# A change to a kernel

A Trainium2 kernel in raw Bass. Each change is traced through the code before it is run; then its result is given, and at the end why.

## The inputs

From the reference program:

~~~python
D_MODEL = 1024
BATCH = 1
SEQ = 256
DEPTH = 1
GRID_W = 64
CTX_LEN = 256
N_BRANCH = 3
D_BR = D_MODEL // 2
HY_ORDER = 2
HY_BANDS = 16
HY_POS_DIM = 1 + 2 * HY_BANDS
HY_FILTER_HID = 64
HY_DECAY_SLOW = 3.07
HY_DECAY_FAST = 15.35
FN_GROUPS = 4
FN_GROUP_W = D_BR // FN_GROUPS
ML_HEADS = 4
ML_HD = D_BR // ML_HEADS
ML_CHUNK = 128
ML_FGATE_LO = 3.0
ML_FGATE_HI = 6.0
P_HY = 3 * D_BR
P_FN = D_BR
P_ML = 4 * D_BR
P_MLG = 4 * ML_HEADS
P_GATE = N_BRANCH * D_MODEL
OFF_FN = P_HY
OFF_ML = OFF_FN + P_FN
OFF_MLG = OFF_ML + P_ML
OFF_GATE = OFF_MLG + P_MLG
P_TOT = OFF_GATE + P_GATE
MOE_GROUPS = 4
MOE_PER_GROUP = 4
MOE_EXPERTS = MOE_GROUPS * MOE_PER_GROUP
MOE_TOPK = 2
EXPERT_HID = D_MODEL // 4
EPS = 1e-6
DEPTH_2 = 2
HEAD_DIM = 64
D_MIX = D_MODEL
A_HEADS = (3 * D_MIX) // (8 * HEAD_DIM)
A_WIDTH = A_HEADS * HEAD_DIM
IDX_HEADS = 4
IDX_DIM = HEAD_DIM
DSA_TOPK_MAX = 256
B_HEADS = D_MIX // (4 * HEAD_DIM)
B_QK_DIM = HEAD_DIM // 2
B_WIDTH = B_HEADS * HEAD_DIM
def setup_inputs(seed=0):
    out = dict(first_inputs(seed))
    for name, value in second_inputs(seed + 1).items():
        if name != "x":
            out[name + "_2"] = value
    return out
def setup_inputs(seed=0):
    import zlib
    import numpy as np
    out = dict(_drawn_inputs(seed))
    spreads = {}
    factors = {'norm1_w': 3.059,
     'norm2_w': 5.322,
     'hy_f_freq': 3.845,
     'ml_conv_b': 8.0,
     'ml_norm_w': 5.69,
     'moe_rg_b': 8.0,
     'moe_re_b': 8.0,
     'diff_lambda_2': 3.7,
     'diff_subln_2': 8.0,
     'g_attn_2': 6.464,
     'g_ffn_2': 5.451,
     'g_final_2': 5.578}
    for name, (base, spread) in spreads.items():
        noise = np.random.default_rng([zlib.crc32(name.encode()), seed]).standard_normal(out[name].shape)
        drawn = base * np.exp(spread * noise) if base else spread * noise
        out[name] = __import__('jax').numpy.asarray(drawn.astype(out[name].dtype))
    for name, factor in factors.items():
        out[name] = (out[name] * factor).astype(out[name].dtype)
    return out
~~~

## The kernel

This version passes the check below. Parts that the changes do not touch are left out, as marked.

~~~python
import math
from contextlib import ExitStack
import concourse.bass as bass
import numpy as np
from concourse import mybir
F32 = mybir.dt.float32
I32 = mybir.dt.int32
ALU = mybir.AluOpType
ACT = mybir.ActivationFunctionType
AX = mybir.AxisListType
P = 128
T = 256
NT = T // P
D = 1024
KD = D // P
DBR = D // 2
NBR = DBR // P
NH = 4
GW, GR = 64, T // 64
ML0 = 3 * DBR + DBR
MLG0 = ML0 + 4 * DBR
GATE0 = MLG0 + 16
E1, E1H = 16, D // 4
FF = 2816
CH = 256
NCH = FF // CH
E2 = 8
A_H, B_H, C_H, HD = 6, 4, 6, 64
O_QA, O_KA, O_VA, O_QI, O_KI, O_WI = 0, 384, 448, 512, 768, 832
O_QB, O_KB, O_VB, O_QC, O_KC, O_VC, D_IN = 836, 1092, 1348, 1604, 1988, 2372, 2756
TOPK = T // 4
EPS, SUB_EPS = 1e-6, 1e-5
MASKED = -1e30
TAKEN = -3e38
ROUND = 12582912.0
TWO_PI = (6.28125, 0.0019350051879882812, 3.019916150957033e-07)
PI = 3.1415925
NS = 3
SLOT = 6144
CONST = {}
# ... lines 41 to 46 left out
NCONST = _at
COLS = [("c", "c", 0, 8), ("c_ctx", "c_ctx", 0, 8), ("c_2", "c_2", 0, 8), ("n1", "norm1_w", 0, 8), ("n2", "norm2_w", 0, 8),
# ... lines 49 to 53 left out
COL = {}
_at = 0
for _n, _s, _r, _k in COLS:
    COL[_n] = _at
    _at += _k
NCOLB = -(-_at // P)
def shape_constants():
    blob = np.zeros((P, NCONST), np.float32)
    def put(name, a):
        o, w = CONST[name]
        blob[: a.shape[0], o:o + w] = a.reshape(a.shape[0], w)
    def rows(a):
        return a.reshape(NT, P, -1).transpose(1, 0, 2)
# ... lines 67 to 93 left out
    put("inv", np.tile(np.concatenate(inv).astype(np.float32), (P, 1)))
    return blob
G1 = E1 // 4
NA = 12
STAGES = ([("ada0", 4, 0)] + 4 * [("ada0", 1, 0), ("in1", 1, 0)]
# ... lines 99 to 102 left out
TURNS = {4: ((0, 1, 2, 1), (0, 2, 1)), NCH: (tuple(c % NS for c in range(NCH)), (2, 0, 1))}
def unit_plan():
    plan, n, used, full = {}, 0, [0] * NS, [0] * NS
    for at, (name, count, body) in enumerate(STAGES):
# ... lines 107 to 135 left out
PLAN = unit_plan()
START = {}
USED = {}
# ... lines 139 to 146 left out
ZQ, ZK, ZFN = 12, 16, 20
R_Z, R_KF, R_KC, R_V1, R_OG, R_VT, ARENA = 0, 6144, 10240, 11264, 13328, 14352, 15376
R_H3, R_SQ, R_PQ, R_DEC, R_W3, R_EXP, R_ROWS = 0, 4096, 8192, 8192, 10240, 12288, 14336
R_PJ, R_FM, R_SM, R_PT, R_IX, R_SEL = 0, 5512, 10376, 12424, 13448, 13960
R_SG, R_AT, R_YA, R_HE, R_SE, R_ST, R_YE, R_IOTA = 0, 512, 1024, 3072, 4096, 4352, 4608, 5632
FM_COLS = (0, 128, 256, 384, 320, 512, 640, 768, 704, 836, 964, 1092, 1220, 1604, 1732, 1860, 1988, 2116, 2244)
FM_QA, FM_KA, FM_QI, FM_KI, FM_QB, FM_KB, FM_QC, FM_KC = 0, (3, 4), 5, (7, 8), 9, 11, 13, 16
NFM = len(FM_COLS)
JOBS = [(br, h0, n, qb) for br, h0, n in (("B", 0, 4), ("B", 4, 4), ("C", 0, 4), ("C", 4, 2), ("A", 0, 4), ("A", 4, 2))
        for qb in range(NT)]
RMS = ("ctx", "x1", "x2", "final1", "a0", "f0", "a1", "f1", "final2")
TRS = ("ctx", "x1", "x2", "a0", "f0", "a1", "f1")
PAIRS, TILE = {4: (0, 2, 1, 3), 2: (0, 1)}, {4: 1, 2: 2}
LAM_INIT = [0.8 - 0.6 * math.exp(-0.3 * l) for l in range(2)]
def build(nc, A, blob_in, out):
    with ExitStack() as ctx:
        def sb(name, shape, dt=F32):
            return ctx.enter_context(nc.sbuf_tensor(name, shape, dt))
        sems = {}
        def sem(name):
            if name not in sems:
                sems[name] = ctx.enter_context(nc.semaphore(name))
            return sems[name]
        ring = sb("ring", [P, NS, SLOT])
        blob = sb("blob", [P, NCONST])
        colv = sb("colv", [P, NCOLB * P])
        x = sb("x", [P, NT, D])
        xn = sb("xn", [P, NT * D])
        hT = sb("hT", [P, KD, T])
        late = sb("late", [P, 2 * D])
        grow = sb("grow", [P, 2, D])
# ... lines 178 to 183 left out
        wmlg = sb("wmlg", [P, KD, 16])
# ... lines 185 to 204 left out
        dn = sb("dn", [P, 16])
# ... lines 206 to 216 left out
        ps = ctx.enter_context(nc.psum_tensor("ps", [P, 8, 512], F32))
        def const(name, n=P):
            o, w = CONST[name]
            return blob[0:n, o:o + w]
        def const2(name):
            return const(name).rearrange("p (b n) -> p b n", b=NT)
        def region(off, *shape):
            n = int(np.prod(shape))
            v = arena[:, off:off + n]
            if len(shape) == 1:
                return v
            names = "abcd"[:len(shape)]
            return v.rearrange(f"p ({' '.join(names)}) -> p {' '.join(names)}", **dict(zip(names, shape)))
        def col(name, k, n=1):
            return colv[:, COL[name] + k:COL[name] + k + n]
        ident = const("ident")
        vrows = region(R_ROWS, NCOLB, P)
        fw1 = region(R_ROWS + 512, 64)[0:33]
        fw2 = region(R_ROWS + 576, 64)[0:64]
        lamr = region(R_ROWS + 640, 2, 4, 32)
        gates = late[0:NH, :].rearrange("p (i d n) -> p i d n", i=2, d=2)
        z = region(R_Z, 24, T)
        kf = region(R_KF, 2, 2, 2 * DBR)
        kc = region(R_KC, NBR, T)
        v1 = region(R_V1, 4, NH, P + 1)
        og = region(R_OG, NT, DBR)
        vt = region(R_VT, NT, DBR)
        macc = region(R_KF, KD, T)
        sgm = region(R_KF + KD * T, 2, NBR, T)
        xn2 = xn[:, :].rearrange("p (b n) -> p b n", b=NT)
        hTc = late[:, :].rearrange("p (k n) -> p k n", k=KD)
        all_ps = ps[:, :, :].rearrange("p b n -> p (b n)")
        full = [sem(f"slot{s}_full") for s in range(NS)]
        used = sem("units_used")
        DMA3 = 48
        block = ctx.enter_context(nc.Block())
        @block.sync
        def _(sp):
            def enter(entry):
                s, free, _ = entry
                if free:
                    sp.wait_ge(used, free)
                return s
            def columns(s, src, width):
                dst = ring[:, s, 0:KD * width].rearrange("p (k n) -> p k n", k=KD)
                for a, b in ((0, 3), (3, 6), (6, 8)):
                    sp.dma_start(dst[:, a:b, :], src[a * P:b * P, :].rearrange("(k p) n -> p k n", p=P)).then_inc(full[s], 16)
            def chunk(s, wg, wu, wd):
                for i, w in enumerate((wg, wu)):
                    sp.dma_start(ring[:, s, i * 2048:(i + 1) * 2048].rearrange("p (k n) -> p k n", k=KD),
                                 w.rearrange("(k p) n -> p k n", p=P)).then_inc(full[s], 16)
                sp.dma_start(ring[:, s, 4096:SLOT].rearrange("p (k n) -> p k n", k=2),
                             wd.rearrange("(k p) n -> p k n", p=P)).then_inc(full[s], 16)
            def straight(name, j):
                s = enter(PLAN[name][0][j])
                h, c = slice(j * 512, (j + 1) * 512), slice(j * CH, (j + 1) * CH)
                if name == "ada0":
                    columns(s, A["ada_w"][0, :, h], 512)
# ... lines 275 to 289 left out
            def gate_and_branch(s, j):
                k, half = divmod(j, 2)
                src = A["w_in"][0, :, GATE0 + j * 512:GATE0 + (j + 1) * 512]
                dst = ring[:, s, 0:4096].rearrange("p (k n) -> p k n", k=KD)
                for a in (0, 4):
                    sp.dma_start(dst[:, a:a + 4, :],
                                 src[a * P:(a + 4) * P, :].rearrange("(k p) n -> p k n", p=P)).then_inc(full[s], 16)
                sp.dma_start(ring[:, s, 4096:SLOT].rearrange("p (k n) -> p k n", k=NBR),
                             A["w_branch"][0, k, :, half * 512:(half + 1) * 512].rearrange("(k p) n -> p k n", p=P)
                             ).then_inc(full[s], 16)
# ... lines 300 to 328 left out
        @block.gpsimd
        def _(pool):
            pool.dma_start(blob[:, :], blob_in).then_inc(sem("consts_in"), 16)
            for name, src, r0, n in COLS:
                a = A[src]
                flat = a.rearrange(" ".join("abcd"[:a.ndim]) + " -> (" + " ".join("abcd"[:a.ndim]) + ")") if a.ndim > 1 else a
                v = flat[r0 * P:(r0 + n) * P].rearrange("(r p) -> r p", p=P)
                at, done = COL[name], 0
                while done < n:
                    b, p = divmod(at + done, P)
                    m = min(n - done, P - p)
                    pool.dma_start(vrows[p:p + m, b, :], v[done:done + m, :]).then_inc(sem("cols_in"), 16)
                    done += m
            pool.dma_start(fw1[:, :], A["hy_f_w1"][0]).then_inc(sem("filter_in"), 16)
            pool.dma_start(fw2[:, :], A["hy_f_w2"][0]).then_inc(sem("filter_in"), 16)
            pool.dma_start(region(R_W3, 2048)[0:64, :], A["hy_f_w3"][0]).then_inc(sem("filter_in"), 16)
            for i, name in enumerate(("hy_f_b1", "hy_f_b2", "hy_f_freq")):
                pool.dma_start(fcol[:, i:i + 1], A[name][0].rearrange("(p a) -> p a", a=1), allow_slow_non_contiguous=True).then_inc(sem("filter_in"), 16)
            pool.dma_start(region(R_DEC, 2048), A["hy_decay"][0].rearrange("o d c -> (o d c)").partition_broadcast(P)
                           ).then_inc(sem("decay_in"), 16)
            pool.dma_start(hT[:, :, :].rearrange("p k n -> p (k n)").rearrange("p (b d) -> p b d", b=NT),
                           A["ctx"][0].rearrange("(b p) d -> p b d", p=P)).then_inc(sem("ctx_in"), 16)
            pool.dma_start(x[:, :, :], A["x"][0].rearrange("(b p) d -> p b d", p=P)).then_inc(sem("x_in"), 16)
            pool.dma_start(rowv[:, :], A["b_in"][0, ML0 + 2 * DBR:MLG0].partition_broadcast(P)).then_inc(sem("rows_in"), 16)
            pool.dma_start(mlnw[:, :], A["ml_norm_w"][0].partition_broadcast(P)).then_inc(sem("rows_in"), 16)
            pool.dma_start(gb[:, :], A["b_in"][0, MLG0:GATE0].rearrange("(g h) -> h g", h=NH), allow_slow_non_contiguous=True).then_inc(sem("rows_in"), 16)
            pool.dma_start(wmlg[:, :, :], A["w_in"][0, :, MLG0:GATE0].rearrange("(k p) n -> p k n", p=P)).then_inc(sem("rows_in"), 16)
            pool.dma_start(rb1[:, 0:4], A["moe_rg_b"][0].partition_broadcast(P)).then_inc(sem("rows_in"), 16)
            pool.dma_start(rb1[:, 4:20], A["moe_re_b"][0].partition_broadcast(P)).then_inc(sem("rows_in"), 16)
            pool.dma_start(rw1[:, :, 0:4], A["moe_rg_w"][0].rearrange("(k p) n -> p k n", p=P)).then_inc(sem("rows_in"), 16)
            pool.dma_start(rw1[:, :, 4:20], A["moe_re_w"][0].rearrange("(k p) n -> p k n", p=P)).then_inc(sem("rows_in"), 16)
            pool.dma_start(rw2[:, :, :], A["w_router_2"][0].rearrange("(k p) n -> p k n", p=P)).then_inc(sem("rows_in"), 16)
            pool.dma_start(subln[:, :, :].rearrange("p a b -> p (a b)"),
                           A["diff_subln_2"].rearrange("a b -> (a b)").partition_broadcast(P)).then_inc(sem("rows_in"), 16)
            pool.dma_start(lamr[:, :, :, :].rearrange("p a b c -> p (a b c)"),
                           A["diff_lambda_2"].rearrange("a b c -> (a b c)").partition_broadcast(P)).then_inc(sem("rows_in"), 16)
            pool.dma_start(posi[:, :], A["positions_2"][0].rearrange("(b p) -> p b", p=P), allow_slow_non_contiguous=True).then_inc(sem("rows_in"), 16)
            pool.wait_ge(sem("ml_gates"), 1)
            pool.dma_start(late[:, 0:D], A["norm_f_w"].partition_broadcast(P)).then_inc(sem("late_in"), 16)
            pool.dma_start(late[:, D:2 * D], A["g_final_2"].partition_broadcast(P)).then_inc(sem("late_in"), 16)
        N_COLS_IN = sum(1 + (COL[n] // P != (COL[n] + k - 1) // P) for n, _, _, k in COLS)
        N_ROWS_IN = 12
        @block.tensor
        def _(pe):
            mm = nc.tensor.matmul
            def unit(entry):
                s, _, n = entry
                pe.wait_ge(full[s], DMA3 * n)
                return s
            def w512(s, k, a=0, n=512, width=512):
                return ring[:, s, k * width + a:k * width + a + n]
            def ada(a, u, bank):
                pe.wait_ge(sem("ada_sum"), NA * a + u + 1)
                s = PLAN[f"ada{a}"][0][u][0]
                for i in range(2 if a == 0 and u < 4 else 1):
                    for m in range(4):
                        o = 64 * i + 4 * u + m
                        last = mm(ps[:, bank, o:o + 1], ring[:, s, 4096 + i * 512 + m * P:4096 + i * 512 + (m + 1) * P],
                                  const("ones")[:, 0:1], start=True, stop=True)
                last.then_inc(used, 1)
            def gate_rows(a):
                pe.wait_ge(sem("diag"), a + 1)
                for g in range(16):
                    last = mm(ps[:, 4 + g // 4, (g % 4) * P:(g % 4 + 1) * P], const("ones"), xn[:, g * P:(g + 1) * P],
                              start=True, stop=True)
                last.then_inc(sem("gaterow_mm"), 1)
# ... lines 395 to 401 left out
            pe.wait_ge(sem("filter_in"), 96)
            mm(ps[0:64, 1, 0:T], fw1[:, :], const("feats", 33), start=True, stop=True).then_inc(sem("filter_mm"), 1)
            pe.wait_ge(sem("filter_h"), 1)
            mm(ps[0:64, 2, 0:T], fw2[:, :], region(R_SQ + 512, T)[0:64, :], start=True, stop=True).then_inc(sem("filter_mm"), 1)
            pe.wait_ge(sem("filter_h"), 2)
            h2 = region(R_SQ + 768, T)
# ... lines 408 to 437 left out
            def turn(name):
                i = TRS.index(name)
                pe.wait_ge(sem("normed"), i + 1)
                for k in range(KD):
                    for b in range(NT):
                        last = nc.tensor.transpose(ps[:, 4 + k // 2, (k % 2) * T + b * P:(k % 2) * T + (b + 1) * P],
                                                   xn2[:, b, k * P:(k + 1) * P], ident)
                last.then_inc(sem("turned"), 1)
            def columns_by(s, src, bank, second=None):
                for m in range(4):
                    if m == 2 and second:
                        pe.wait_ge(*second)
                    for k in range(KD):
                        last = mm(ps[:, bank + m // 2, (m % 2) * T:(m % 2 + 1) * T], w512(s, k, m * P, P), src[:, k, :],
                                  start=k == 0, stop=k == KD - 1)
                return last
            def rows_by(s, src, bank, n=512, second=None):
                for b in range(NT):
                    if b and second:
                        pe.wait_ge(*second)
                    for k in range(KD):
                        last = mm(ps[:, bank + b, 0:n], src[:, k, b * P:(b + 1) * P], w512(s, k, 0, n, n),
                                  start=k == 0, stop=k == KD - 1)
                return last
# ... lines 462 to 466 left out
            for g in range(4):
                ada(0, 4 + g, 2 * g + 1)
                s = unit(entries[g])
                columns_by(s, hT, 2 * g, (sem("mod_in"), 2 + g)).then_inc(used, 1)
            s = unit(entries[4])
            pe.wait_ge(sem("z_in"), 1)
            columns_by(s, hT, 0).then_inc(sem("k_mm"), 1)
            pe.wait_ge(sem("z_in"), 2)
            columns_by(s, hTc, 2).then_inc(used, 1)
            pe.wait_ge(sem("z_in"), 3)
            ada(0, 8, 5)
            s = unit(entries[5])
            columns_by(s, hT, 4, (sem("mod_in"), 6)).then_inc(used, 1)
            s = unit(entries[6])
            pe.wait_ge(sem("z_in"), 4)
            rows_by(s, hT, 6).then_inc(sem("vo_mm"), 1)
            pe.wait_ge(sem("z_in"), 5)
            rows_by(s, hTc, 0).then_inc(used, 1)
            pe.wait_ge(sem("z_in"), 6)
            ada(0, 9, 3)
            s = unit(entries[7])
            rows_by(s, hT, 2, second=(sem("mod_in"), 7)).then_inc(used, 1)
            pe.wait_ge(sem("rows_in"), 16 * N_ROWS_IN)
            pe.wait_ge(sem("z_in"), 7)
            pe.wait_ge(sem("vo_in"), 1)
            for g in range(4):
                for i, src in enumerate((hTc, hT)):
                    for k in range(KD):
                        last = mm(ps[0:NH, 4 + g, i * T:(i + 1) * T], wmlg[:, k, g * NH:(g + 1) * NH], src[:, k, :],
                                  start=k == 0, stop=k == KD - 1)
            last.then_inc(sem("gates_mm"), 1)
            pe.wait_ge(sem("vo_in"), 3)
            for b in range(NT):
                for g in range(4):
                    last = mm(ps[:, 2 * b + g // 2, (g % 2) * T:(g % 2 + 1) * T], z[:, ZFN + g, b * P:(b + 1) * P], const("ccsc"),
                              start=True, stop=True)
            last.then_inc(sem("fnet_mm"), 1)
            pe.wait_ge(sem("fnet_in"), 1)
            pe.wait_ge(sem("vo_in"), 4)
            ab = xn[:, :].rearrange("p (b g n) -> p b g n", b=NT, g=4)
            for g in range(4):
                for i, (b, table) in enumerate((b, t) for b in range(NT) for t in range(2)):
                    last = mm(ps[:, 4 + g // 2, (g % 2) * T:(g % 2 + 1) * T], ab[:, b, g, table * P:(table + 1) * P],
                              const2(("cl", "sl")[table])[:, b, :], start=i == 0, stop=i == 3)
            last.then_inc(sem("fnet_mm"), 1)
            for o in range(2):
                pe.wait_ge(sem("hy_u"), o + 1)
                for b in range(NT):
                    for c in range(NBR):
                        last = nc.tensor.transpose(ps[:, b, c * P:(c + 1) * P], z[:, c, b * P:(b + 1) * P], ident)
                last.then_inc(sem("hy_t"), 1)
                pe.wait_ge(sem("hy_rows"), o + 1)
# ... lines 519 to 581 left out
            for j, entry in enumerate(PLAN["merge"][0]):
# ... lines 583 to 588 left out
                s = unit(entry)
                columns_by(s, hT, base).then_inc(sem("mg_mm"), 1)
                pe.wait_ge(sem("mod_in"), 10 + j)
                y0 = (0, ZFN, ZQ)[k]
# ... lines 593 to 598 left out
            def out_proj(name, src):
                for half, entry in enumerate(PLAN[name][0]):
                    if name == "out1":
                        ada(1, 9 + half, 4 + half)
                    s = unit(entry)
                    rows_by(s, src, 2 * half).then_inc(used, 1)
            def chunk_mm(s, n, first, last_, read, src=hT, cols=T, base=4):
                for hb in range(2):
                    pe.wait_ge(sem("act_ready"), n - 1 + hb)
# ... lines 608 to 636 left out
                def gather(j):
                    pe.wait_ge(ready, j + 1)
                    for k in range(KD):
                        for b in range(NT):
                            last = mm(ps[:, 2 + k // 4, (k % 4) * P:(k % 4 + 1) * P], xn2[:, b, k * P:(k + 1) * P], sel[:, b, :],
                                      start=b == 0, stop=b == NT - 1)
                    last.then_inc(g, 1)
                def place(j):
                    for b in range(NT):
                        nc.tensor.transpose(ps[:, 0, b * P:(b + 1) * P], sel[:, b, :], ident)
                    for b in range(NT):
                        last = mm(ps[:, 0, T:T + experts], sel[:, b, :], comb[:, b, bass.ds(j * experts, experts)],
                                  start=b == 0, stop=b == NT - 1)
                    last.then_inc(t, 1)
# ... lines 651 to 677 left out
            def router(rw, n, i):
                for b in range(NT):
                    for k in range(KD):
                        last = mm(ps[:, 3, b * 32:b * 32 + n], hT[:, k, b * P:(b + 1) * P], rw[:, k, :],
                                  start=k == 0, stop=k == KD - 1)
                last.then_inc(sem("router_mm"), 1)
# ... lines 684 to 691 left out
            for l in range(2):
# ... lines 693 to 695 left out
                for j, ((c, w), entry) in enumerate(zip(IN2_COLS, PLAN[f"in2_{l}"][0])):
# ... lines 697 to 699 left out
                    if j >= 4:
                        pe.wait_ge(sem("pj_in"), 6 * l + j - 3)
                    rows_by(s, hT, 2 * (j % 4), w).then_inc(used, 1)
                    if j == 0:
                        gate_rows(l + 1)
# ... lines 705 to 792 left out
        def _(act):
            ac = nc.scalar.activation
            def sqrt_of(i, width, src, dst):
                act.wait_ge(sem("ms"), i)
                ac(dst, src, ACT.Sqrt).then_inc(sem("std"), 1)
            act.wait_ge(sem("cols"), 1)
            ac(cact[:, :], col("c", 0, 24), ACT.Silu).then_inc(sem("c_act"), 1)
            for i in range(2):
                act.wait_ge(sem("filter_a"), i + 1)
# ... lines 802 to 819 left out
            for g, (dst, b0, bank) in enumerate(((z[:, 0:4], 0, 0), (z[:, 4:8], 4, 2), (z[:, 8:12], 8, 4), (z[:, 12:16], 16, 6),
# ... lines 821 to 825 left out
                for m in range(4):
                    last = ac(dst[:, m, :], ps[:, bank + m // 2, (m % 2) * T:(m % 2 + 1) * T], ACT.Identity, bias=col("bz", b0 + m))
                last.then_inc(sem("z_in"), 1)
            act.wait_ge(sem("conv_qk"), 1)
            ac(z[:, ZQ:ZQ + 8, :], z[:, ZQ:ZQ + 8, :], ACT.Silu)
            ac(kc, kc, ACT.Silu).then_inc(sem("ml_silu"), 1)
            act.wait_ge(sem("vo_in"), 3)
            ac(og, og, ACT.Sigmoid).then_inc(sem("o_gate"), 1)
            act.wait_ge(sem("fnet_mm"), 1)
            ac(xn[:, :], all_ps[:, 0:2048], ACT.Copy).then_inc(sem("fnet_in"), 1)
            act.wait_ge(sem("fnet_mm"), 2)
            ac(z[:, ZFN:ZFN + 4, :], ps[:, 4:6, :].rearrange("p b (a n) -> p (b a) n", a=2), ACT.Copy).then_inc(sem("fnet_in"), 1)
# ... lines 838 to 845 left out
            act.drain()
            ac(gm, gm, ACT.Ln, bias=1.0).then_inc(sem("ml_softplus"), 1)
            act.wait_ge(sem("ml_cols_mm"), 1)
            ac(en[:, :], ps[:, 1, 32:48], ACT.Exp, scale=-1.0).then_inc(sem("ml_cols"), 1)
# ... lines 850 to 854 left out
            act.wait_ge(sem("ml_t"), 1)
            ac(z[:, ZQ:ZQ + 4, :], ps[:, 2:4, :].rearrange("p b (a n) -> p (b a) n", a=2), ACT.Copy).then_inc(sem("ml_yT"), 1)
            for j in range(6):
                k, half = divmod(j, 2)
# ... lines 859 to 865 left out
            def chunk_silu(n, cols=T):
                for hb in range(2):
                    act.wait_ge(sem("gu_mm"), n - 1 + hb)
                    act.wait_ge(sem("act_ready"), n - 1 + hb)
                    ac(region(R_SG, 2, T)[:, hb, 0:cols], ps[:, hb, 0:cols], ACT.Silu).then_inc(sem("gate_silu"), 1)
            def moe_silu(i, units, hidden):
                act.wait_ge(sem("flag"), i + 1)
                over = act.value_load(flags[P - 1:P, i:i + 1], min_val=0, max_val=1)
                with act.If(over > 0):
                    with act.Fori(0, units) as c:
                        chunk_silu(c * 2 + hidden + 2)
                with act.Else():
                    with act.Fori(0, units) as c:
                        chunk_silu(c * 2 + hidden + 2, P)
                act.drain()
# ... lines 881 to 888 left out
            for l in range(2):
# ... lines 890 to 910 left out
                def exps(j):
                    _, _, n, qb = JOBS[j]
                    ns = (qb + 1) * P
                    act.wait_ge(sem("row_max"), len(JOBS) * l + j + 1)
                    for i in range(n):
                        last = ac(sm[:, j % 2, i, 0:ns], sm[:, j % 2, i, 0:ns], ACT.Exp, bias=amx[:, j % 2, i:i + 1],
                                  accum_out=asum[:, j % 2, i:i + 1])
                    last.then_inc(sem("exped"), 1)
# ... lines 919 to 931 left out
                act.wait_ge(sem("y_t"), l + 1)
                ac(hT[:, :, :], ps[:, 4:8, :].rearrange("p b (a n) -> p (b a) n", a=2), ACT.Copy).then_inc(sem("yT"), 1)
                sqrt_of(8 + 3 * l, 2, st[:, 0:2], std)
                if l == 0:
# ... lines 936 to 944 left out
        def _(dve):
            v = nc.vector
            fence = dve.drain
            def bc(ap, *shape):
                return ap.to_broadcast(list(shape))
            def reduce_angle(r, a, k):
                v.tensor_scalar(k, a, 1.0 / (2 * math.pi), ROUND, ALU.mult, ALU.add)
                fence()
                v.tensor_scalar(k, k, ROUND, None, ALU.subtract)
                fence()
                v.scalar_tensor_tensor(r, k, -TWO_PI[0], a, ALU.mult, ALU.add)
                fence()
                v.scalar_tensor_tensor(r, k, -TWO_PI[1], r, ALU.mult, ALU.add)
                fence()
                v.scalar_tensor_tensor(r, k, -TWO_PI[2], r, ALU.mult, ALU.add)
                fence()
                return v.tensor_scalar(r, r, PI, -PI, ALU.min, ALU.max)
            def ada_sum(a, u):
                s, _, n = PLAN[f"ada{a}"][0][u]
                dve.wait_ge(full[s], DMA3 * n)
                vectors = (0, 8) if a == 0 and u < 4 else (0,) if a == 0 else (16,)
                for k in range(KD):
                    if k:
                        fence()
                    for i, c in enumerate(vectors):
                        acc = ring[:, s, 4096 + i * 512:4096 + (i + 1) * 512]
                        w = ring[:, s, k * 512:(k + 1) * 512]
                        if k == 0:
                            last = v.tensor_scalar(acc, w, cact[:, c:c + 1], None, ALU.mult)
                        else:
                            last = v.scalar_tensor_tensor(acc, w, cact[:, c + k:c + k + 1], acc, ALU.mult, ALU.add)
                last.then_inc(sem("ada_sum"), 1)
            def mod_in(a, u0, u1, bank):
                dve.wait_ge(used, USED[f"ada{a}"][u1 - 1])
                if a == 0 and u0 == 0:
                    v.tensor_copy(modc[:, :], ps[:, bank, 64:80])
                v.tensor_copy(modn[:, 4 * u0:4 * u1], ps[:, bank, 4 * u0:4 * u1]).then_inc(sem("mod_in"), 1)
            v.memset(dn[:, :], 0.0).then_inc(sem("act_ready"), 2)
            v.memset(comb[:, :, :], 0.0)
            v.memset(slots[:, :, :], 0.0)
            dve.wait_ge(sem("cols_t"), 1)
            total = sum(k for *_, k in COLS)
            v.tensor_copy(colv[:, 0:total], ps[:, 0, 0:total]).then_inc(sem("cols"), 1)
            dve.wait_ge(sem("filter_in"), 96)
            a, k = (region(R_SQ + i * 256 + 1024, T)[0:64, :] for i in range(2))
# ... lines 990 to 1041 left out
            def ada_first(a, gain):
                fence()
                v.tensor_tensor(mod[:, 0:16], modn[:, 0:16], col(f"ab{a}", 0, 16), ALU.add)
                fence()
                v.scalar_tensor_tensor(ga[:, 0:8], mod[:, 8:16], 1.0, col(gain, 0, 8), ALU.add, ALU.mult)
                fence()
            def ada_rest(a, gain):
                fence()
                v.tensor_tensor(mod[:, 16:48], modn[:, 16:48], col(f"ab{a}", 16, 32), ALU.add)
                fence()
                v.scalar_tensor_tensor(ga[:, 8:16], mod[:, 32:40], 1.0, col(gain, 0, 8), ALU.add, ALU.mult)
                fence()
            def gate_rows(a):
                for g in range(16):
                    c = 16 + g if g < 8 else 32 + g
                    last = v.tensor_scalar(xn[:, g * P:(g + 1) * P], ident, mod[:, c:c + 1], None, ALU.mult)
                last.then_inc(sem("diag"), 1)
                dve.wait_ge(sem("gaterow_mm"), a + 1)
                v.tensor_copy(grow[:, :, :].rearrange("p a n -> p (a n)"), all_ps[:, 2048:4096]).then_inc(sem("gaterow_in"), 1)
                fence()
            def rstd(i, src):
                for b in range(NT):
                    v.tensor_tensor_reduce(xn2[:, b, :], src[:, b, :], src[:, b, :], 1.0, 0.0, ALU.mult, ALU.add, st[:, b:b + 1])
                fence()
                v.tensor_scalar(st[:, 0:2], st[:, 0:2], 1.0 / D, EPS, ALU.mult, ALU.add).then_inc(sem("ms"), 1)
                dve.wait_ge(sem("std"), i)
                v.reciprocal(st[:, 4:6], st[:, 2:4])
                fence()
            def norm(i, src, n, dst, gain, shift):
                rstd(i, src)
                for b in range(NT):
                    last = v.tensor_scalar(xn2[:, b, :], src[:, b, :], st[:, 4 + b:5 + b], None, ALU.mult)
                last.then_inc(sem("normed"), 1)
                dve.wait_ge(sem("turned"), n)
                for k in range(KD):
                    last = v.tensor_scalar(dst[:, k, :], ps[:, 4 + k // 2, (k % 2) * T:(k % 2 + 1) * T],
                                           gain[:, k:k + 1], shift[:, k:k + 1], ALU.mult, ALU.add)
                last.then_inc(sem("hT_ready"), 1)
            ada_first(0, "n1")
            v.tensor_tensor(modc[:, :], modc[:, :], col("ab0", 0, 16), ALU.add)
            fence()
            v.scalar_tensor_tensor(gac[:, :], modc[:, 8:16], 1.0, col("n1", 0, 8), ALU.add, ALU.mult)
            fence()
            dve.wait_ge(sem("ctx_in"), 16)
            norm(1, hT[:, :, :].rearrange("p k n -> p (k n)").rearrange("p (b d) -> p b d", b=NT), 1, hTc, gac, modc)
            dve.wait_ge(sem("x_in"), 16)
            norm(2, x, 2, hT, ga, mod)
            for g in range(4):
                mod_in(0, 4 + g, 5 + g, 2 * g + 1)
                ada_sum(0, 5 + g)
            def conv(j0, count, w, wcount, bias, acc, part):
                acc = acc.rearrange("p (a r c) -> p a r c", a=2, c=GW)
                with dve.Fori(part * count // 4, (part + 1) * count // 4) as i:
                    blocks = (i, i + count // 2)
                    grids = [z[:, bass.ds(b + j0, 1), :].rearrange("p a (r c) -> p (a r) c", c=GW) for b in blocks]
                    for a, b in enumerate(blocks):
                        v.tensor_copy(acc[:, a], bc(colv[:, bass.ds(b + COL[bias], 1)].unsqueeze(2), P, GR, GW))
                    fence()
                    for dr in (-1, 0, 1):
                        for dc in (-1, 0, 1):
                            if dr == dc == 0:
                                continue
                            ro, co = slice(max(0, -dr), GR - max(0, dr)), slice(max(0, -dc), GW - max(0, dc))
                            ri, ci = slice(max(0, dr), GR - max(0, -dr)), slice(max(0, dc), GW - max(0, -dc))
                            tap = ((dr + 1) * 3 + dc + 1) * wcount + COL[w]
                            for a, b in enumerate(blocks):
                                v.scalar_tensor_tensor(acc[:, a, ro, co], grids[a][:, ri, ci], colv[:, bass.ds(b + tap, 1)],
                                                       acc[:, a, ro, co], ALU.mult, ALU.add)
                            fence()
                    for a, b in enumerate(blocks):
                        v.scalar_tensor_tensor(grids[a], grids[a], colv[:, bass.ds(b + 4 * wcount + COL[w], 1)], acc[:, a],
                                               ALU.mult, ALU.add)
                    fence()
            def conv_kc():
                acc = region(R_VT, NH, T)
                for h in range(NH):
                    v.tensor_scalar(acc[:, h, :], kc[:, h, :], col("mcw", 4 * 8 + 4 + h), col("mcb", 4 + h), ALU.mult, ALU.add)
                fence()
                for tap, (o, i) in ((3, (slice(1, T), slice(0, T - 1))), (5, (slice(0, T - 1), slice(1, T)))):
                    for h in range(NH):
                        v.scalar_tensor_tensor(acc[:, h, o], kc[:, h, i], col("mcw", tap * 8 + 4 + h), acc[:, h, o], ALU.mult, ALU.add)
                    fence()
                v.tensor_copy(kc, acc).then_inc(sem("conv_qk"), 1)
            dve.wait_ge(sem("z_in"), 3)
            conv(0, 12, "hcw", 12, "hcb", xn[:, 0:2 * T], 0)
            mod_in(0, 8, 9, 5)
            ada_sum(0, 9)
            conv(0, 12, "hcw", 12, "hcb", xn[:, 0:2 * T], 1)
            def v_in(sb0, bank):
                for b in range(NT):
                    last = v.tensor_tensor(v1[:, sb0 + b, :, 0:P], ps[:, bank + b, :].rearrange("p (h n) -> p h n", h=NH),
                                           rowv[:, 0:DBR].rearrange("p (h n) -> p h n", h=NH), ALU.add)
                last.then_inc(sem("vo_in"), 1)
            dve.wait_ge(sem("vo_mm"), 1)
            v_in(2, 6)
            mod_in(0, 9, 10, 3)
            dve.wait_ge(sem("z_in"), 6)
            conv(ZQ, 8, "mcw", 8, "mcb", region(R_VT, 2 * T), 0)
            dve.wait_ge(used, USED["in1"][6])
            v_in(0, 0)
            dve.wait_ge(used, USED["in1"][7])
            for b in range(NT):
                last = v.tensor_tensor(og[:, b, :], ps[:, 2 + b, :], rowv[:, DBR:2 * DBR], ALU.add)
            last.then_inc(sem("vo_in"), 1)
            conv(ZQ, 8, "mcw", 8, "mcb", region(R_VT, 2 * T), 1)
            dve.wait_ge(sem("gates_mm"), 1)
            for g in range(4):
                last = v.tensor_scalar(gates[:, g % 2, g // 2, :], ps[0:NH, 4 + g, :], gb[:, g:g + 1], None, ALU.add)
            last.then_inc(sem("vo_in"), 1)
            conv_kc()
            fence()
            v.memset(dn[:, 4:5], 0.0).then_inc(sem("hy_u"), 1)
            yy = xn[:, :].rearrange("p (r n) -> p r n", r=2)
            dve.wait_ge(sem("fnet_mm"), 2)
            flat_vt = region(R_VT, 1024)
            ada_sum(0, NA - 2)
            ada_sum(0, NA - 1)
            for o in range(2):
                if o:
                    ada_sum(1, 1)
                dve.wait_ge(sem("hy_spec"), o + 1)
                ur, us = all_ps[:, 0:1024], all_ps[:, 1024:2048]
                kr, ki = (kf[:, o, r, :] for r in range(2))
                if o == 0:
                    mod_in(0, NA - 2, NA, 4)
                v.tensor_tensor(yy[:, 0, :], ur, kr, ALU.mult)
                v.tensor_tensor(flat_vt, us, ki, ALU.mult)
# ... lines 1169 to 1185 left out
                fence()
                v.tensor_tensor(z[:, 0:4, :], vt4, z[:, 4 * (o + 1):4 * (o + 2), :], ALU.mult).then_inc(sem("hy_u"), 1)
            ada_rest(0, "n2")
            mod_in(1, 0, 3, 4)
# ... lines 1190 to 1202 left out
            def scans(dst, src, op, second):
                v.tensor_tensor_scan(dst[:, 0, :], src[:, 0, :], second(src[:, 0, :]), 0.0, op, op)
                v.tensor_tensor_scan(dst[:, 1, 0:T][:, ::-1], src[:, 1, 0:T][:, ::-1], second(src[:, 1, 0:T][:, ::-1]), 0.0, op, op)
                fence()
                v.tensor_tensor_scan(dst[:, 1, T:2 * T][:, ::-1], src[:, 1, T:2 * T][:, ::-1],
                                     second(src[:, 1, T:2 * T][:, ::-1]), dst[:, 1, 0:1], op, op)
                fence()
# ... lines 1210 to 1214 left out
            dve.wait_ge(sem("ml_silu"), 1)
            v.tensor_scalar(z[:, ZQ:ZQ + 4, :], z[:, ZQ:ZQ + 4, :], float(P) ** -0.5, None, ALU.mult).then_inc(sem("ml_qk"), 1)
            dve.wait_ge(sem("ml_cols_mm"), 1)
            v.tensor_copy(gcol[:, :], ps[:, 0, 0:32]).then_inc(sem("ml_cols"), 1)
# ... lines 1219 to 1221 left out
            def weight_args(j):
                h, d = divmod(j, 2)
                w = xn[:, (j % 2) * 1024:(j % 2 + 1) * 1024].rearrange("p (s n) -> p s n", s=4)
                if j >= 2:
                    dve.wait_ge(sem("ml_pv"), j - 1)
                for s in range(4):
                    c = (d * 4 + s) * 4 + h
                    last = v.tensor_scalar(w[:, s, :], ps[:, 2 + 2 * d + h // 2, (h % 2) * T:(h % 2 + 1) * T], gcol[:, c:c + 1], 0.0,
                                           ALU.add, ALU.min)
                last.then_inc(sem("ml_w"), 1)
# ... lines 1232 to 1282 left out
            for j in range(6):
# ... lines 1284 to 1291 left out
                if k == 0:
                    v.tensor_tensor(part, sgm[:, j % 2], proj, ALU.mult).then_inc(sem("merged"), 1)
                else:
                    v.tensor_tensor(sgm[:, j % 2], sgm[:, j % 2], proj, ALU.mult)
                    fence()
                    v.tensor_tensor(part, part, sgm[:, j % 2], ALU.add).then_inc(sem("merged"), 1)
            def out_add(stage):
                for half in range(2):
                    h = slice(half * 512, (half + 1) * 512)
                    if stage == "out1":
                        mod_in(1, 9 + half, 10 + half, 4 + half)
                        ada_sum(1, 10 + half)
                    dve.wait_ge(used, USED[stage][half])
                    v.tensor_tensor(xn2[:, :, h], ps[:, 2 * half:2 * half + 2, :], bc(grow[:, 0, h].unsqueeze(1), P, NT, 512), ALU.mult)
                    fence()
                    v.tensor_tensor(x[:, :, h], x[:, :, h], xn2[:, :, h], ALU.add)
                fence()
            def first_of(dst, val, m, n, eq, cs):
                v.tensor_scalar(eq, val, m, None, ALU.is_equal)
                fence()
                v.tensor_tensor_scan(cs, eq, const("zero")[:, 0:n], 0.0, ALU.add, ALU.add)
                fence()
                v.scalar_tensor_tensor(dst, cs, 1.0, eq, ALU.is_equal, ALU.mult)
                fence()
            def top2(b, val, n):
                r = rt[:, b, :]
                v.tensor_reduce(r[:, 32:33], val, AX.X, ALU.max)
                fence()
                first_of(r[:, 48:48 + n], val, r[:, 32:33], n, r[:, 64:64 + n], r[:, 72:72 + n])
                v.scalar_tensor_tensor(r[:, 80:80 + n], r[:, 48:48 + n], TAKEN, val, ALU.mult, ALU.add)
                fence()
                v.tensor_reduce(r[:, 33:34], r[:, 80:80 + n], AX.X, ALU.max)
                fence()
                first_of(r[:, 56:56 + n], r[:, 80:80 + n], r[:, 33:34], n, r[:, 64:64 + n], r[:, 72:72 + n])
                v.tensor_tensor(r[:, 30:31], r[:, 33:34], r[:, 32:33], ALU.subtract).then_inc(sem("rt_max"), 1)
# ... lines 1327 to 1383 left out
            def chunk_act(n, cols=T):
                for hb in range(2):
                    dve.wait_ge(sem("gate_silu"), n - 1 + hb)
                    v.tensor_tensor(region(R_AT, 2, T)[:, hb, 0:cols], region(R_SG, 2, T)[:, hb, 0:cols],
                                    ps[:, hb, cols:2 * cols], ALU.mult).then_inc(sem("act_ready"), 1)
            def moe_act(name, i, jobs, experts, chunks, hidden):
# ... lines 1390 to 1401 left out
                def select(j):
                    for b in range(NT):
                        last = v.tensor_scalar(sel[:, b, :], iota, slots[:, b, bass.ds(j, 1)], None, ALU.is_equal)
                    last.then_inc(sem(f"{name}_sel"), 1)
                def gathered(j):
                    dve.wait_ge(sem(f"{name}_gathered"), j + 1)
                    for k in range(KD):
                        last = v.tensor_scalar(he[:, k, :], ps[:, 2 + k // 4, (k % 4) * P:(k % 4 + 1) * P],
                                               ga[:, 8 + k:9 + k], mod[:, 24 + k:25 + k], ALU.mult, ALU.add)
                    last.then_inc(sem(f"{name}_he"), 1)
                    dve.wait_ge(sem(f"{name}_placed"), j + 1)
                    v.tensor_copy(selT, ps[:, 0, 0:T])
                    v.tensor_copy(wslot[:, 0:experts], ps[:, 0, T:T + experts]).then_inc(sem(f"{name}_selT"), 1)
# ... lines 1415 to 1429 left out
                with dve.Else():
                    v.memset(selT, 0.0)
                    v.memset(ye, 0.0).then_inc(sem(f"{name}_zero"), 1)
                    v.memset(dn[:, :], 0.0).then_inc(sem(f"{name}_ye"), 1)
                    select(0)
                    gathered(0)
# ... lines 1436 to 1452 left out
            def ffn_add(src):
                v.tensor_tensor(xn2, src, bc(grow[:, 1, :].unsqueeze(1), P, NT, D), ALU.mult)
                fence()
                return v.tensor_tensor(x[:, :, :], x[:, :, :], xn2, ALU.add)
# ... lines 1457 to 1619 left out
_INS = ["x", "c", "ctx", "c_ctx", "ada_w", "ada_b", "norm1_w", "norm2_w", "w_in", "b_in", "hy_conv_w", "hy_conv_b", "hy_f_w1",
# ... lines 1621 to 1625 left out
def kernel(**inputs):
# ... lines 1627 to 1630 left out
    for name in _INS:
        a = np.ascontiguousarray(inputs[name])
        arrays[f"in_{name}"] = a
        aps[name] = nc.dram_tensor(f"in_{name}", a.shape, mybir.dt.from_np(a.dtype), kind="ExternalInput").ap()
    aps["b_in_gate"] = aps["b_in"][:, GATE0:GATE0 + 3 * D]
    arrays["in_tables"] = shape_constants()
    tables = nc.dram_tensor("in_tables", (P, NCONST), F32, kind="ExternalInput").ap()
    out = nc.dram_tensor("out_y", (1, T, D), F32, kind="ExternalOutput").ap()
# ... lines 1639 to 1642 left out
~~~

## The check

Each version is built for the chip and then run in the instruction-level simulator with its race detector on. The run must end, and the outputs must be finite and agree with the reference within bounds. A version can fail by a data race, a semaphore race, a deadlock, NaN or inf, wrong values, a read of memory that it has not written, or a refusal by the build. The simulator fills memory that was never written with NaN and refuses most reads of bytes that still belong to an earlier tile.

## Change 1, to the kernel above

~~~diff
--- before.py
+++ after.py
@@ -249,6 +249,29 @@
         full = [sem(f"slot{s}_full") for s in range(NS)]
         used = sem("units_used")
         DMA3 = 48
+        def conv(eng, ops, j0, count, w, wcount, bias, acc, part):
+            acc = acc.rearrange("p (a r c) -> p a r c", a=2, c=GW)
+            with eng.Fori(part * count // 4, (part + 1) * count // 4) as i:
+                blocks = (i, i + count // 2)
+                grids = [z[:, bass.ds(b + j0, 1), :].rearrange("p a (r c) -> p (a r) c", c=GW) for b in blocks]
+                for a, b in enumerate(blocks):
+                    ops.tensor_copy(acc[:, a], colv[:, bass.ds(b + COL[bias], 1)].unsqueeze(2).to_broadcast([P, GR, GW]))
+                eng.drain()
+                for dr in (-1, 0, 1):
+                    for dc in (-1, 0, 1):
+                        if dr == dc == 0:
+                            continue
+                        ro, co = slice(max(0, -dr), GR - max(0, dr)), slice(max(0, -dc), GW - max(0, dc))
+                        ri, ci = slice(max(0, dr), GR - max(0, -dr)), slice(max(0, dc), GW - max(0, -dc))
+                        tap = ((dr + 1) * 3 + dc + 1) * wcount + COL[w]
+                        for a, b in enumerate(blocks):
+                            ops.scalar_tensor_tensor(acc[:, a, ro, co], grids[a][:, ri, ci], colv[:, bass.ds(b + tap, 1)],
+                                                   acc[:, a, ro, co], ALU.mult, ALU.add)
+                        eng.drain()
+                for a, b in enumerate(blocks):
+                    ops.scalar_tensor_tensor(grids[a], grids[a], colv[:, bass.ds(b + 4 * wcount + COL[w], 1)], acc[:, a],
+                                           ALU.mult, ALU.add)
+                eng.drain()
         block = ctx.enter_context(nc.Block())
         @block.sync
         def _(sp):
@@ -366,6 +389,19 @@
             pool.wait_ge(sem("ml_gates"), 1)
             pool.dma_start(late[:, 0:D], A["norm_f_w"].partition_broadcast(P)).then_inc(sem("late_in"), 16)
             pool.dma_start(late[:, D:2 * D], A["g_final_2"].partition_broadcast(P)).then_inc(sem("late_in"), 16)
+            pool.wait_ge(sem("z_in"), 6)
+            g = nc.gpsimd
+            for part in range(2):
+                conv(pool, g, ZQ, 8, "mcw", 8, "mcb", grow[:, 0, 0:2 * T], part)
+            acc = grow[:, 0, :].rearrange("p (h n) -> p h n", h=NH)
+            for h in range(NH):
+                g.tensor_scalar(acc[:, h, :], kc[:, h, :], col("mcw", 4 * 8 + 4 + h), col("mcb", 4 + h), ALU.mult, ALU.add)
+            pool.drain()
+            for tap, (o, i) in ((3, (slice(1, T), slice(0, T - 1))), (5, (slice(0, T - 1), slice(1, T)))):
+                for h in range(NH):
+                    g.scalar_tensor_tensor(acc[:, h, o], kc[:, h, i], col("mcw", tap * 8 + 4 + h), acc[:, h, o], ALU.mult, ALU.add)
+                pool.drain()
+            g.tensor_copy(kc, acc).then_inc(sem("conv_qk"), 1)
         N_COLS_IN = sum(1 + (COL[n] // P != (COL[n] + k - 1) // P) for n, _, _, k in COLS)
         N_ROWS_IN = 12
         @block.tensor
@@ -1089,44 +1125,12 @@
             for g in range(4):
                 mod_in(0, 4 + g, 5 + g, 2 * g + 1)
                 ada_sum(0, 5 + g)
-            def conv(j0, count, w, wcount, bias, acc, part):
-                acc = acc.rearrange("p (a r c) -> p a r c", a=2, c=GW)
-                with dve.Fori(part * count // 4, (part + 1) * count // 4) as i:
-                    blocks = (i, i + count // 2)
-                    grids = [z[:, bass.ds(b + j0, 1), :].rearrange("p a (r c) -> p (a r) c", c=GW) for b in blocks]
-                    for a, b in enumerate(blocks):
-                        v.tensor_copy(acc[:, a], bc(colv[:, bass.ds(b + COL[bias], 1)].unsqueeze(2), P, GR, GW))
-                    fence()
-                    for dr in (-1, 0, 1):
-                        for dc in (-1, 0, 1):
-                            if dr == dc == 0:
-                                continue
-                            ro, co = slice(max(0, -dr), GR - max(0, dr)), slice(max(0, -dc), GW - max(0, dc))
-                            ri, ci = slice(max(0, dr), GR - max(0, -dr)), slice(max(0, dc), GW - max(0, -dc))
-                            tap = ((dr + 1) * 3 + dc + 1) * wcount + COL[w]
-                            for a, b in enumerate(blocks):
-                                v.scalar_tensor_tensor(acc[:, a, ro, co], grids[a][:, ri, ci], colv[:, bass.ds(b + tap, 1)],
-                                                       acc[:, a, ro, co], ALU.mult, ALU.add)
-                            fence()
-                    for a, b in enumerate(blocks):
-                        v.scalar_tensor_tensor(grids[a], grids[a], colv[:, bass.ds(b + 4 * wcount + COL[w], 1)], acc[:, a],
-                                               ALU.mult, ALU.add)
-                    fence()
-            def conv_kc():
-                acc = region(R_VT, NH, T)
-                for h in range(NH):
-                    v.tensor_scalar(acc[:, h, :], kc[:, h, :], col("mcw", 4 * 8 + 4 + h), col("mcb", 4 + h), ALU.mult, ALU.add)
-                fence()
-                for tap, (o, i) in ((3, (slice(1, T), slice(0, T - 1))), (5, (slice(0, T - 1), slice(1, T)))):
-                    for h in range(NH):
-                        v.scalar_tensor_tensor(acc[:, h, o], kc[:, h, i], col("mcw", tap * 8 + 4 + h), acc[:, h, o], ALU.mult, ALU.add)
-                    fence()
-                v.tensor_copy(kc, acc).then_inc(sem("conv_qk"), 1)
             dve.wait_ge(sem("z_in"), 3)
-            conv(0, 12, "hcw", 12, "hcb", xn[:, 0:2 * T], 0)
+            conv(dve, v, 0, 12, "hcw", 12, "hcb", xn[:, 0:2 * T], 0)
             mod_in(0, 8, 9, 5)
             ada_sum(0, 9)
-            conv(0, 12, "hcw", 12, "hcb", xn[:, 0:2 * T], 1)
+            conv(dve, v, 0, 12, "hcw", 12, "hcb", xn[:, 0:2 * T], 1)
+            v.memset(dn[:, 4:5], 0.0).then_inc(sem("hy_u"), 1)
             def v_in(sb0, bank):
                 for b in range(NT):
                     last = v.tensor_tensor(v1[:, sb0 + b, :, 0:P], ps[:, bank + b, :].rearrange("p (h n) -> p h n", h=NH),
@@ -1135,22 +1139,16 @@
             dve.wait_ge(sem("vo_mm"), 1)
             v_in(2, 6)
             mod_in(0, 9, 10, 3)
-            dve.wait_ge(sem("z_in"), 6)
-            conv(ZQ, 8, "mcw", 8, "mcb", region(R_VT, 2 * T), 0)
             dve.wait_ge(used, USED["in1"][6])
             v_in(0, 0)
             dve.wait_ge(used, USED["in1"][7])
             for b in range(NT):
                 last = v.tensor_tensor(og[:, b, :], ps[:, 2 + b, :], rowv[:, DBR:2 * DBR], ALU.add)
             last.then_inc(sem("vo_in"), 1)
-            conv(ZQ, 8, "mcw", 8, "mcb", region(R_VT, 2 * T), 1)
             dve.wait_ge(sem("gates_mm"), 1)
             for g in range(4):
                 last = v.tensor_scalar(gates[:, g % 2, g // 2, :], ps[0:NH, 4 + g, :], gb[:, g:g + 1], None, ALU.add)
             last.then_inc(sem("vo_in"), 1)
-            conv_kc()
-            fence()
-            v.memset(dn[:, 4:5], 0.0).then_inc(sem("hy_u"), 1)
             yy = xn[:, :].rearrange("p (r n) -> p r n", r=2)
             dve.wait_ge(sem("fnet_mm"), 2)
             flat_vt = region(R_VT, 1024)
~~~

### Trace

1. The diff, hunk by hunk.
 - Hunk 1 adds a shared `conv(eng, ops, ...)` ahead of the Block. It touches `z`, `colv` and an accumulator passed in.
 - Hunk 2 appends work to the gpsimd program, after the two `late_in` DMAs: `pool.wait_ge(sem("z_in"), 6)`, both parts of the `ZQ` convolution with accumulator `grow[:, 0, 0:2 * T]`, and the `kc` convolution with accumulator `grow[:, 0, :]`. It ends in `.then_inc(sem("conv_qk"), 1)`.
 - Hunk 3 deletes the vector-engine `conv` and `conv_kc`, makes the Hyena calls `conv(dve, v, ...)`, and puts the `hy_u` memset right after them.
 - Hunk 4 deletes both vector `ZQ` convolutions, `conv_kc()`, a fence, the old `hy_u` memset and `dve.wait_ge(sem("z_in"), 6)`.

2. Shared `conv`, Hyena use. With `count` 12, part 0 runs i = 0..2 with blocks (0,6), (1,7), (2,8), and part 1 runs i = 3..5 with blocks up to (5,11). All 12 blocks are covered once, as in the deleted version. Each tap round ends in `eng.drain()`, the same call that `fence = dve.drain` made. `to_broadcast([P, GR, GW])` equals `bc(..., P, GR, GW)`. The text is equivalent for the vector engine.

3. `conv` on Pool: `count` 8, part 0 gives i = 0,1 with blocks (0,4), (1,5); part 1 gives i = 2,3 with blocks (2,6), (3,7). Added to ZQ = 12 these are z blocks 12..19. The accumulator is 2*T = 512 floats and `grow[:, 0]` is 1024 wide, so it fits. For `kc`, `acc` is NH*T = 4*256 = 1024 floats, exactly `grow[:, 0, :]`.

4. Operand placement on Pool. `z`, `colv`, `kc` and `grow` are all SBUF tensors, so the ban on GpSimd touching PSUM is not met. Every operand keeps its own partitions, so each Q7 core reads only what it wrote itself, and a drain stands between dependent rounds. Whether the builder accepts `scalar_tensor_tensor` on this engine is something the Trainium skill does not say; that remains a small open risk.

5. Are the Pool inputs complete at `z_in` >= 6? The tensor program issues groups in the order z 0:4, 4:8, 8:12, 12:16, then entries[4] with hT (z 16:20), then hTc (kc). The scalar loop increments `z_in` once per group, so six increments cover z 12..19 and `kc`. `colv` is written before `cols`, on which the scalar engine waits before any group. The inputs are ready.

6. `hy_u` moved earlier: could the tensor engine transpose too soon into banks 0 and 1? Its wait `pe.wait_ge(sem("hy_u"), o + 1)` sits after its waits on `fnet_in` 1 and `vo_in` 4 and after the second `fnet_mm`. The first guards the banks 0..3 that scalar copies out; the second follows all the vector reads of the gate banks. The Hyena convolution ends in a drain ahead of the memset, so z 0..3 is final. No early start results.

7. Now the position of the Pool work. The preceding lines are `pool.wait_ge(sem("ml_gates"), 1)` and the two DMAs into `late`. Pool runs its waits in program order, so no convolution starts until `ml_gates` reaches 1. Question: can `ml_gates` be incremented without `conv_qk`, which now only Pool raises?

8. What `ml_gates` protects. `gates = late[0:NH, :]...` shares bytes with the DMA targets `late[:, 0:D]` and `late[:, D:2 * D]`. The increment therefore has to follow the use of the gates, whose values are written by the vector engine at the `last.then_inc(sem("vo_in"), 1)` that makes `vo_in` 4. The increment itself lies in omitted lines, so each engine's possible positions are followed.

9. Scalar engine. After the z_in loop it executes `act.wait_ge(sem("conv_qk"), 1)`, and only then `ml_silu`, the wait for `vo_in` 3, `o_gate`, and `ac(xn[:, :], all_ps[:, 0:2048], ACT.Copy).then_inc(sem("fnet_in"), 1)`. The omitted gate work next to `ac(gm, gm, ACT.Ln, bias=1.0)` follows all of that. With `conv_qk` at 0 the engine stops at the first of these lines and `fnet_in` stays 0.

10. Tensor engine. It raises `gates_mm`, waits for `vo_in` 3, raises `fnet_mm` to 1, then meets `pe.wait_ge(sem("fnet_in"), 1)`. With `fnet_in` at 0 it stops there. The lines from `gates_mm` to this wait are printed and none increments `ml_gates`. The second `fnet_mm` is never issued.

11. Vector engine. It writes the gates, raising `vo_in` to 4. The printed lines following are the definition of `yy` and `dve.wait_ge(sem("fnet_mm"), 2)`. `fnet_mm` is at 1, so it stops. No `ml_gates` increment stands between the gate write and this wait, and the softplus and scan code all lies beyond it.

12. Pool and sync. Pool itself is in the wait. The sync program streams weights into the ring, and has no read of the gates. So an increment that comes after the gates exist must be past the scalar wait on `conv_qk`, the tensor wait on `fnet_in`, or the vector wait on `fnet_mm` 2.

13. The cycle in values: `conv_qk` = 0 needs Pool past `ml_gates` >= 1; `ml_gates` = 0 needs an engine past `conv_qk`, `fnet_in` 1 or `fnet_mm` 2; `fnet_in` = 0 needs scalar past `conv_qk` >= 1. Could the earlier version have had the same loop? There the vector engine raised `conv_qk` through `conv_kc()` before its `fnet_mm` wait, with no use of `ml_gates`, so the loop was open.

14. Remaining place: `grow[:, 0]` as scratch. The vector engine fills `grow` from PSUM in `gate_rows(a)`, and the call for a = 0 is in omitted lines. A clash could matter only once Pool runs, which step 13 excludes.

15. Weighing. The Pool legality question in step 4 is an unknown with nothing printed against it. The cycle holds on every schedule, because all its waits are in fixed program order. The forecast is that scalar, tensor, vector and Pool stop against each other, and the run never ends.

Verdict before the run: it deadlocks (chance of passing: 3 in 100).

### Result

The version was refused by the build.

~~~text
ValueError: I-652: Engine Pool is invalid for TensorScalarPtr instruction. Must be DVE. A scalar_tensor_tensor runs only on the Vector engine (DVE), and the compiler refuses the program. Use nc.vector.scalar_tensor_tensor
  line 1637, in kernel: build(nc, aps, tables, out)
  line 352, in build: @block.gpsimd
  line 395, in _: conv(pool, g, ZQ, 8, "mcw", 8, "mcb", grow[:, 0, 0:2 * T], part)
  line 268, in conv: ops.scalar_tensor_tensor(acc[:, a, ro, co], grids[a][:, ri, ci], colv[:, bass.ds(b + tap, 1)],
~~~

## Trying a fix

I-652 says that Pool cannot run `scalar_tensor_tensor`; line 395 passes `g` to the shared `conv`, whose line 268 issues it. The final update in `conv` and the two `kc` tap rounds repeat the slip. The change set this off by running vector code on Pool. A repair has to supply the multiply and the add as two `tensor_tensor` instructions with a drain between and scratch for the product. Broadcast weights also avoid pointer scalars in `tensor_scalar`. The refusal came before any run, so it hid the cycle of steps 7 to 13: `conv_qk` stands behind Pool's `ml_gates` wait. The convolutions must precede that wait. Moving only the wait and its two DMAs behind them keeps the work on Pool.

~~~diff
--- before.py
+++ after.py
@@ -250,6 +250,19 @@
         used = sem("units_used")
         DMA3 = 48
-        def conv(eng, ops, j0, count, w, wcount, bias, acc, part):
+        def madd(eng, ops, jobs):
+            if jobs[0][4] is None:
+                for dst, src, wt, add, _ in jobs:
+                    ops.scalar_tensor_tensor(dst, src, wt, add, ALU.mult, ALU.add)
+                return
+            for dst, src, wt, add, prod in jobs:
+                wide = wt if len(prod.shape) == 2 else wt.unsqueeze(2)
+                ops.tensor_tensor(prod, src, wide.to_broadcast(list(prod.shape)), ALU.mult)
+            eng.drain()
+            for dst, src, wt, add, prod in jobs:
+                ops.tensor_tensor(dst, prod, add, ALU.add)
+        def conv(eng, ops, j0, count, w, wcount, bias, acc, part, tmp=None):
             acc = acc.rearrange("p (a r c) -> p a r c", a=2, c=GW)
+            if tmp is not None:
+                tmp = tmp.rearrange("p (a r c) -> p a r c", a=2, c=GW)
             with eng.Fori(part * count // 4, (part + 1) * count // 4) as i:
                 blocks = (i, i + count // 2)
@@ -265,11 +278,11 @@
                         ri, ci = slice(max(0, dr), GR - max(0, -dr)), slice(max(0, dc), GW - max(0, -dc))
                         tap = ((dr + 1) * 3 + dc + 1) * wcount + COL[w]
-                        for a, b in enumerate(blocks):
-                            ops.scalar_tensor_tensor(acc[:, a, ro, co], grids[a][:, ri, ci], colv[:, bass.ds(b + tap, 1)],
-                                                   acc[:, a, ro, co], ALU.mult, ALU.add)
+                        madd(eng, ops, [(acc[:, a, ro, co], grids[a][:, ri, ci], colv[:, bass.ds(b + tap, 1)],
+                                         acc[:, a, ro, co], None if tmp is None else tmp[:, a, ro, co])
+                                        for a, b in enumerate(blocks)])
                         eng.drain()
-                for a, b in enumerate(blocks):
-                    ops.scalar_tensor_tensor(grids[a], grids[a], colv[:, bass.ds(b + 4 * wcount + COL[w], 1)], acc[:, a],
-                                           ALU.mult, ALU.add)
+                madd(eng, ops, [(grids[a], grids[a], colv[:, bass.ds(b + 4 * wcount + COL[w], 1)], acc[:, a],
+                                 None if tmp is None else tmp[:, a])
+                                for a, b in enumerate(blocks)])
                 eng.drain()
         block = ctx.enter_context(nc.Block())
@@ -387,20 +400,21 @@
                            A["diff_lambda_2"].rearrange("a b c -> (a b c)").partition_broadcast(P)).then_inc(sem("rows_in"), 16)
             pool.dma_start(posi[:, :], A["positions_2"][0].rearrange("(b p) -> p b", p=P), allow_slow_non_contiguous=True).then_inc(sem("rows_in"), 16)
+            pool.wait_ge(sem("z_in"), 6)
+            g = nc.gpsimd
+            for part in range(2):
+                conv(pool, g, ZQ, 8, "mcw", 8, "mcb", grow[:, 0, 0:2 * T], part, grow[:, 0, 2 * T:4 * T])
+            acc = grow[:, 0, :].rearrange("p (h n) -> p h n", h=NH)
+            prod = grow[:, 1, :].rearrange("p (h n) -> p h n", h=NH)
+            madd(pool, g, [(acc[:, h, :], kc[:, h, :], col("mcw", 4 * 8 + 4 + h),
+                            col("mcb", 4 + h).to_broadcast([P, T]), prod[:, h, :]) for h in range(NH)])
+            pool.drain()
+            for tap, (o, i) in ((3, (slice(1, T), slice(0, T - 1))), (5, (slice(0, T - 1), slice(1, T)))):
+                madd(pool, g, [(acc[:, h, o], kc[:, h, i], col("mcw", tap * 8 + 4 + h), acc[:, h, o], prod[:, h, o])
+                               for h in range(NH)])
+                pool.drain()
+            g.tensor_copy(kc, acc).then_inc(sem("conv_qk"), 1)
             pool.wait_ge(sem("ml_gates"), 1)
             pool.dma_start(late[:, 0:D], A["norm_f_w"].partition_broadcast(P)).then_inc(sem("late_in"), 16)
             pool.dma_start(late[:, D:2 * D], A["g_final_2"].partition_broadcast(P)).then_inc(sem("late_in"), 16)
-            pool.wait_ge(sem("z_in"), 6)
-            g = nc.gpsimd
-            for part in range(2):
-                conv(pool, g, ZQ, 8, "mcw", 8, "mcb", grow[:, 0, 0:2 * T], part)
-            acc = grow[:, 0, :].rearrange("p (h n) -> p h n", h=NH)
-            for h in range(NH):
-                g.tensor_scalar(acc[:, h, :], kc[:, h, :], col("mcw", 4 * 8 + 4 + h), col("mcb", 4 + h), ALU.mult, ALU.add)
-            pool.drain()
-            for tap, (o, i) in ((3, (slice(1, T), slice(0, T - 1))), (5, (slice(0, T - 1), slice(1, T)))):
-                for h in range(NH):
-                    g.scalar_tensor_tensor(acc[:, h, o], kc[:, h, i], col("mcw", tap * 8 + 4 + h), acc[:, h, o], ALU.mult, ALU.add)
-                pool.drain()
-            g.tensor_copy(kc, acc).then_inc(sem("conv_qk"), 1)
         N_COLS_IN = sum(1 + (COL[n] // P != (COL[n] + k - 1) // P) for n, _, _, k in COLS)
         N_ROWS_IN = 12
~~~

Pool now issues only copies and `tensor_tensor`, and raises `conv_qk` before waiting on `ml_gates`, so both faults close. Products use the free half of `grow[:, 0]`, then `grow[:, 1]`; each fits exactly. The first vector write of `grow` likely follows the second `fnet_mm`, hence `conv_qk`. The risks are a left-out early use of `grow`, a refusal of broadcasts with register offsets, and an ordering that the deleted vector work supplied to left-out code. None shows in print. Chance of passing: 76 in 100.

The patched version passed the check.

The run confirms that the build accepts the patched Pool code and that the check then passes; it was not run on a chip. The patch cures the refusal and gives up the fused multiply-add and the `late` DMAs' place ahead of the convolutions. No run tested the reordering alone, and the cycle rests partly on the left-out `ml_gates` increment. "The convolutions must precede that wait" holds only while Pool issues those DMAs: another engine's queue could take them. "Pool now issues only copies and `tensor_tensor`" fits its compute work; it still issues DMAs. "A repair has to supply the multiply and the add as two `tensor_tensor` instructions" is too strong: issuing the calls on `v` again would also answer the message, at the price of taking the work off Pool.

## Why change 1 failed

The rule comes from the build's message: `scalar_tensor_tensor` belongs to the Vector engine alone, so shapes, SBUF placement and semaphore values do not enter. Before the change `conv` and `conv_kc` issued it on `v`, which protected these lines. Their `conv_qk` increment also came from the vector program, ahead of its `fnet_mm` wait and with no use of `ml_gates`.

On a chip. The build refuses this version, so no program exists and nothing reaches a chip.

The trace in hindsight. Step 4 went wrong. It checked memory and partitions, met the question whether the builder accepts the instruction on this engine, and left it as "a small open risk"; step 15 then ranked it below the deadlock as having "nothing printed against it". The printed code held a hint, not a proof: every `scalar_tensor_tensor` in the printed lines of the original is called on `v`, and the change issues them on `nc.gpsimd` too. Step 4 also says that each Q7 core "reads only what it wrote itself". That fits the accumulator, but the scalar engine writes the first values of `z` and `kc`, and the vector engine writes `colv`; the wait for `z_in` 6 of step 5 orders those reads.

The deadlock that step 15 and the verdict forecast is therefore not the failure that occurred, and no run has shown it. The printed waits of steps 7 to 13 support it, but the place of the `ml_gates` increment was inferred, so "on every schedule" is a little strong. The patched version has no such cycle, because Pool raises `conv_qk` before it waits for `ml_gates`. Step 14 set the clash over `grow` aside because Pool would never run; in the patched version Pool does run, with `grow` as scratch, and the race detector reported nothing.

To carry over. When a change moves instructions from `nc.vector` to another engine, check that each one is allowed on that engine as well as tracing the semaphores: `scalar_tensor_tensor` runs only on the Vector engine, whatever its operands are.
